# A change to a kernel

A Trainium2 kernel in raw Bass. Each change is traced through the code before it is run; then its result is given, and at the end why.

## The inputs

From the reference program:

~~~python
D_MODEL = 1024
BATCH = 1
SEQ = 1024
DEPTH = 2
DEC_BATCH = 8
DEC_SEQ = 4
PAST_LEN = 2048
PAGE_SIZE = 128
HEAD_DIM = 64
SSD_HEADS = 8
SSD_INNER = SSD_HEADS * HEAD_DIM
SSD_GROUPS = 2
SSD_STATE = 64
SSD_CONV_W = 4
SSD_CONV_DIM = SSD_INNER + 2 * SSD_GROUPS * SSD_STATE
SSD_CHUNK = 128
ATT_HEADS = 4
ATT_WIDTH = ATT_HEADS * HEAD_DIM
IDX_HEADS = 4
IDX_DIM = 64
TOPK_MAX = 256
Q_BLOCK = 128
ROPE_THETA = 10000.0
CC_GROUPS = 4
CC_WIDTH = CC_GROUPS * HEAD_DIM
CC_CONV_W = 31
MIX_WIDTH = SSD_INNER + ATT_WIDTH + CC_WIDTH
D_FF = 2816
FFN_CONV_W = 3
ALPHA = (2 * DEPTH) ** 0.25
BETA = (8 * DEPTH) ** -0.25
EPS = 1e-5
IN_SIZES = (SSD_INNER, SSD_CONV_DIM, SSD_HEADS,
            ATT_WIDTH, ATT_WIDTH, ATT_WIDTH,
            IDX_HEADS * IDX_DIM, IDX_DIM, IDX_HEADS,
            2 * CC_WIDTH)
D_IN = sum(IN_SIZES)
kernel_name = 'hybrid_ssd_dsa_conformer_decoder_step'
~~~

The reference program's inputs, by name, type and shape:

~~~text
x_prompt: float32 [1, 1024, 1024]
x_sample: float32 [8, 4, 1024]
cache_k: float32 [160, 2, 128, 4, 64]
cache_v: float32 [160, 2, 128, 4, 64]
cache_kidx: float32 [160, 2, 128, 64]
page_table: int32 [8, 16]
state_ssm: float32 [8, 2, 8, 64, 64]
state_ssd_conv: float32 [8, 2, 3, 768]
state_cc_conv: float32 [8, 2, 30, 256]
state_ffn_conv: float32 [8, 2, 2, 5632]
ln0_g: float32 [1024]
ln0_b: float32 [1024]
w_in: float32 [2, 1024, 2892]
ssd_conv_w: float32 [2, 4, 768]
ssd_conv_b: float32 [2, 768]
ssd_dt_bias: float32 [2, 8]
ssd_a_log: float32 [2, 8]
ssd_d: float32 [2, 8]
ssd_norm_g: float32 [2, 512]
cc_conv_w: float32 [2, 31, 256]
cc_conv_b: float32 [2, 256]
cc_ln_g: float32 [2, 256]
cc_ln_b: float32 [2, 256]
w_out: float32 [2, 1024, 1024]
ln1_g: float32 [2, 1024]
ln1_b: float32 [2, 1024]
ffn_w_up: float32 [2, 1024, 5632]
ffn_conv_w: float32 [2, 3, 5632]
ffn_conv_b: float32 [2, 5632]
ffn_w_down: float32 [2, 2816, 1024]
ln2_g: float32 [2, 1024]
ln2_b: float32 [2, 1024]
~~~

## The kernel

This version passes the check below. Parts that the changes do not touch are left out, as marked.

~~~python
from contextlib import ExitStack
import numpy as np
import concourse.bass as bass
from concourse import mybir
F32 = mybir.dt.float32
I32 = mybir.dt.int32
BF16 = mybir.dt.bfloat16
F16 = mybir.dt.float16
F32R = mybir.dt.float32r
ALU = mybir.AluOpType
ACT = mybir.ActivationFunctionType
AX = mybir.AxisListType
D_MODEL, SEQ, DEPTH, DEC_BATCH, DEC_SEQ, PAST_LEN, PAGE = 1024, 1024, 2, 8, 4, 2048, 128
# ... lines 14 to 17 left out
CC_WIDTH, CC_W, D_FF, FFN_W = 256, 31, 2816, 3
ALPHA, EPS = (2 * DEPTH) ** 0.25, 1e-5
P = 128
NS = DEC_BATCH * DEC_SEQ
TOK = SEQ + NS
KT = D_MODEL // P
PAGES = PAST_LEN // PAGE
NCHUNK = SEQ // P
FF = D_FF // P
# ... lines 27 to 31 left out
QUARTERS = 4
QKEYS = PAST_LEN // QUARTERS
THIRD = TOK // 3
COLS = [(0, 512), (512, 512), (SEQ, NS)]
T_KI, T_QI, T_XBC, T_GATE, T_GLU, T_Z, T_K, T_Q, T_V = 0, 1, 3, 9, 11, 13, 17, 19, 21
# ... lines 37 to 46 left out
V_LN1G, V_LN1B, V_LN2G, V_LN2B = _cols(KT), _cols(KT), _cols(KT), _cols(KT)
V_FFW, V_FFB = _cols(2 * FF * FFN_W), _cols(2 * FF)
V_ALOG, V_DTB = _cols(SSD_HEADS), _cols(1)
NVEC = _at
CONSTS = {}
# ... lines 52 to 64 left out
SLOT = KT * P
NSLOT = 4
ROWS = DEC_BATCH * 16
JOBS = [("in", T_KI), ("in", T_QI), ("dup",), ("rotdup",), ("turn",), ("in", T_QI + 1), ("rot", T_QI), ("rot", T_QI + 1)]
N_IDX = len(JOBS)
for _j in range(T_XBC, N_IN):
    if _j == T_V:
        JOBS.append(("mean", "cc"))
    if _j == T_V + 1:
        JOBS.append(("var", "cc"))
    JOBS.append(("in", _j))
    if _j - 1 in (T_K, T_K + 1, T_Q, T_Q + 1):
# ... lines 77 to 84 stand in the diff
    JOBS += [("up", _i) for _i in range(_up, _end)] + [("down", _g, _j) for _j in range(KT)]
    _up = _end
JOB = {name: n for n, name in enumerate(JOBS)}
STREAM = DEC_BATCH * PAGES // 4
LOADS = [("in", _j) for _j in range(T_XBC)] + [("kidx", _g) for _g in range(STREAM)]
LOADS += [("in", _j) for _j in range(T_XBC, N_IN)]
QUADS = DEC_BATCH // 4
LOADS += [(_k, _g) for _k in ("key", "value") for _g in range(STREAM)]
LOADS += [n for n in JOBS if n[0] in ("out", "up", "down")]
SLOTS, ARRIVED = {}, {}
_sum = [0] * NSLOT
for _n, _name in enumerate(LOADS):
    SLOTS[_name] = _n % NSLOT
# ... lines 98 to 104 stand in the diff
SCORED = [(i, h) for i in range(2, NCHUNK) for h in range(IDX_HEADS)]
CHUNKS = [(c * P, P) for c in range(NCHUNK)] + [(SEQ, NS)]
NORM_SKIP = {"cc": 0, "rms": 1}
NORM_ORDER = {"cc": 1, "rms": 2}
LN_FIRST = {"ln0": 0, "ln1": 0, "ln2": THIRDS}
IDX_SCALE, ATT_SCALE = HEAD ** -0.5, HEAD ** -0.5
WORK_SIZE = 25584
def build(nc, xT, w_in, w_out, w_up, w_down, vec, ln0, const, pages, cache_k, cache_v, cache_kidx,
          ssm_in, ssd_in, cc_in, ffn_in, yT, kT_out, v_out, ki_out, ssm_p, ssm_s, ssd_out, cc_out, ffn_out):
    ctx = ExitStack()
    with ctx:
        def sb(name, shape, dt=F32):
            return ctx.enter_context(nc.sbuf_tensor(name, shape, dt))
        def sem(name):
            return ctx.enter_context(nc.semaphore(name))
# ... lines 120 to 123 left out
        X, X_PARTS = sb_twice("X", [P, KT, TOK])
        MIX, MIX_PARTS = sb_twice("MIX", [P, KT, TOK])
        VEC = sb("VEC", [P, NVEC])
# ... lines 127 to 130 left out
        MEAN = {256: sb("MEAN256", [P, P]), 512: sb("MEAN512", [P, P]), 1024: sb("MEAN1024", [P, P])}
        EPSC = sb("EPSC", [P, 1])
        EXPA = sb("EXPA", [P, SSD_HEADS])
        RING, RING_PARTS = sb_twice("RING", [P, NSLOT, SLOT])
        WHIGH_PLAIN, WHIGH = sb_twice("WHIGH", [P, 2, SLOT])
        WORK, WORK_PARTS = sb_twice("WORK", [P, WORK_SIZE])
        PS = ctx.enter_context(nc.psum_tensor("PS", [P, 8 * 512], F32))
        def c(name, rows=P):
            at, w = CONSTS[name]
# ... lines 140 to 142 left out
        at = [0]
        def view(*dims, parts=False):
            n = int(np.prod(dims))
            a = (WORK_PARTS if parts else WORK)[:, at[0]:at[0] + n]
            at[0] += n
            assert at[0] <= WORK_SIZE, at[0]
            if len(dims) == 2:
                return a.rearrange("p (a b) -> p a b", a=dims[0])
            if len(dims) == 3:
                return a.rearrange("p (a b c) -> p a b c", a=dims[0], b=dims[1])
            return a
# ... lines 154 to 159 left out
        QI = view(2, TOK)
# ... lines 161 to 172 left out
        FOUND, TRIED, GREATER, SIGN, RANK, NEED, CUT = (view(NSETS) for _ in range(7))
# ... lines 174 to 178 left out
        at[0] = xbc_at
# ... lines 180 to 182 left out
        at[0] = rest
        CC = view(2, CC_LEN)
        at[0] = qi_at
# ... lines 186 to 189 left out
        at[0] = rest
        RELU = view(SKEYS)
        at[0] = xbc_at
# ... lines 193 to 201 left out
        at[0] = qi_at
# ... lines 203 to 210 left out
        at[0] = rest
# ... lines 212 to 219 left out
        at[0] = xbc_at
# ... lines 221 to 223 left out
        REPQ = view(QUADS, P)
        SMAXES, SMAX = view(QUADS, QUARTERS + 1), view(QUADS)
        SSUMS, SSUM = view(QUADS, 2), view(QUADS)
        assert at[0] <= kept
        at[0] = qi_at
        PRT = view(PAGES + 1, P)
        OUTS = view(QUADS, 256)
        assert at[0] <= common
# ... lines 232 to 237 stand in the diff
        HIDH = view(NHID, TOK, parts=True)
        hid_at = at[0]
# ... lines 240 to 247 stand in the diff
            return ring(name)[:, 0:1024].rearrange("p (j n) -> p j n", j=4)
        const_loaded, set_up, cleared, engines_done, acked = (sem(n) for n in (
            "const_loaded", "set_up", "cleared", "engines_done", "acked"))
        x_loaded, vector_first_step = [sem(f"x_loaded{t}") for t in range(THIRDS)], sem("vector_first_step")
        stage_done = sem("stage_done")
        full = [sem("bank_set_full0"), sem("bank_set_full1")]
        free = [sem("bank_set_free0"), sem("bank_set_free1")]
        loaded = [sem(f"slot_loaded{s}") for s in range(NSLOT)]
        vec_loaded, hist_loaded, stored = sem("vec_loaded"), sem("hist_loaded"), sem("stored")
        vector_step, scalar_step, pool_step = sem("vector_step"), sem("scalar_step"), sem("pool_step")
        hist_set, saved, conv_done, silu_done, cc_ready = (sem(n) for n in (
            "history_set", "states_saved", "conv_done", "silu_done", "cc_ready"))
        soft_v, soft_a = sem("softplus_by_vector"), sem("softplus_by_scalar")
        ln_ready, ln_sq, ln_used, ln_std, ln_mul, ln_out = (sem(n) for n in (
            "norm_ready", "norm_squared", "norm_squares_used", "norm_rstd", "norm_scaled", "norm_out"))
        tot = {n: sem("third_" + n) for n in ("sum", "mean", "centred", "squared", "taken", "var", "rstd", "inverse",
                                              "scaled", "out")}
        idx_full, idx_relu, idx_added = sem("index_products"), sem("index_relu"), sem("index_added")
        tr_full, tr_copied, tr_used = sem("pages_turned"), sem("pages_copied"), sem("pages_used")
        v_used = sem("values_used")
        ssm_loaded = sem("ssm_loaded")
        k_turned, k_copied, k_used, k_fresh, k_kept = (sem(n) for n in (
            "keys_turned", "keys_copied", "keys_used", "fresh_keys_scored", "key_scores_kept"))
        ssd = {n: sem("ssd_" + n) for n in ("da", "cum", "seg", "ws", "turned", "taken", "scores", "sums", "decay",
                                            "weighed", "y", "h", "state", "masked", "first_group")}
        att = {n: sem("att_" + n) for n in ("scores", "inverted", "masked", "exp", "normed", "turned", "copied", "out",
                                            "out_read")}
# ... lines 275 to 280 stand in the diff
            "up_history", "up_convolved", "gate_done", "hidden_done", "ffn_state_saved"))
        layer_sems = range(stage_done.num, ffn_saved.num + 1)
        block = ctx.enter_context(nc.Block())
        def load_pages(eng, layer, name, pages_of_group):
# ... lines 285 to 287 left out
            for j in pages_of_group:
                at_page = 4 * g + j if kind == "kidx" else (4 * (g // PAGES) + j) * PAGES + g % PAGES
                page = eng.value_load(PT[0:1, at_page:at_page + 1], min_val=0, max_val=cache_k.shape[0] - 1)
                eng.dma_start(RING[:, SLOTS[name], j * w:(j + 1) * w], cache[page, layer, :, :]
                              ).then_inc(loaded[SLOTS[name]], 16)
        class Steps:
            def __init__(self, eng, s):
                self.eng, self.sem, self.n = eng, s, 0
# ... lines 296 to 301 left out
            def then_wait(self, ins):
                ins.then_inc(self.sem, 1)
                self.n += 1
                self.eng.wait_ge(self.sem, self.n)
        class Stages:
            def __init__(self, eng):
                self.eng, self.n = eng, 0
            def end(self):
                self.n += 1
                self.eng.drain().then_inc(stage_done, 1)
                self.eng.wait_ge(stage_done, 4 * self.n)
        def between_layers(eng):
            eng.drain().then_inc(engines_done, 1)
            eng.wait_ge(cleared, 1)
            eng.drain().then_inc(acked, 1)
# ... lines 317 to 321 left out
        def thirds(n):
            b = 3 * (n % 2) * 512
            return PS[:, b:b + 3 * 512].rearrange("p (a b) -> p a b", a=3)[:, :, 0:THIRD]
        def in_thirds(a):
# ... lines 326 to 337 stand in the diff
            eng.wait_ge(free[n % 2], n // 2 + 1)
        def samples(a, seg_len, first, n):
            return a.rearrange("p (b s) -> p b s", s=seg_len)[:, :, first:first + n]
# ... lines 341 to 344 left out
        def norm_tmp(name):
            if name == "cc":
                return [MIX[:, 4, :], MIX[:, 5, :]], CC[:, 0, 0:TOK]
            return [WORK[:, xbc_at:xbc_at + TOK], WORK[:, xbc_at + TOK:xbc_at + 2 * TOK]], WORK[:, qi_at:qi_at + TOK]
        def third_of(a, t):
            return a[..., t * THIRD:(t + 1) * THIRD]
# ... lines 351 to 357 stand in the diff
            return bank(7 if name == "ln1" else 3 + t, THIRD)
        def norm_width(name):
            return MEAN[{"cc": CC_WIDTH, "rms": SSD_INNER}[name]]
        @block.sync
        def _(sp):
            for t in range(THIRDS):
                sp.dma_start(third_of(X[:, :, :], t), third_of(xT, t)).then_inc(x_loaded[t], 16)
            for dst, src in ((LN0[:, :], ln0), (CONST[:, :], const), (PT[:, :], pages)):
                sp.dma_start(dst, src).then_inc(const_loaded, 16)
            sp.wait_ge(const_loaded, 48)
            with sp.Fori(0, DEPTH) as layer:
                sp.wait_ge(engines_done, 4)
                sp.drain()
                sp.sem_clear(layer_sems)
                sp.sem_clear(engines_done)
                sp.drain().then_inc(cleared, 1)
# ... lines 374 to 382 left out
                for n, name in enumerate(LOADS):
                    kind, slot = name[0], n % NSLOT
                    if name == ("kidx", 0):
                        sp.wait_ge(stage_done, 4 * 1)
                        store(ki_out[layer, :, :], KID[0:HEAD, :])
                    elif name == ("key", NSLOT):
                        sp.wait_ge(saved, 8)
                        store(ssd_out[layer, :, :, :], SSDO[:, :, :])
                        store(cc_out[layer, :, :, :], CCO[:, :, :])
                        sp.wait_ge(stage_done, 4 * 3)
                        sp.dma_start(HS[:, :, :, :], ssm_in[layer, :, :, :, :]).then_inc(ssm_loaded, 16)
                        for t in range(2):
                            store(kT_out[layer, t, :, :], KTL[:, t, :])
                        store(v_out[layer, 0:P, 0:NCHUNK, :], VTOK[:, 0:NCHUNK, :])
                        store(v_out[layer, 0:NS, NCHUNK, :], VTOK[0:NS, NCHUNK, :])
                    elif name == ("value", NSLOT):
                        sp.wait_ge(ssd["state"], NCHUNK)
# ... lines 400 to 407 stand in the diff
                        if old[0] in ("in", "out", "up", "down"):
                            await_full(sp, JOB[old])
                        elif old[0] == "value":
                            sp.wait_ge(v_used, old[1] + 1)
                        elif old[0] == "key":
                            sp.wait_ge(k_used, old[1] + 1)
                        else:
                            sp.wait_ge(tr_full, old[1] + 1)
                    if kind in ("kidx", "key", "value"):
                        load_pages(sp, layer, name, {"kidx": (0, 1), "key": (0, 1, 2, 3), "value": (0, 1, 2)}[kind])
# ... lines 418 to 424 stand in the diff
                        first, w = name[1] * FG * P, split_width(name) * P
                        sp.dma_start(RING[:, slot, 0:w], w_down[layer, name[2], :, first:first + w]
                                     ).then_inc(loaded[slot], 16)
                sp.wait_ge(ffn_saved, 2 * FF)
                store(ffn_out[layer, :, :, :], FFO[:, :, :])
                for t in range(THIRDS - 1):
                    sp.wait_ge(tot["out"], KT * (LN_FIRST["ln2"] + t + 1))
                    store(third_of(yT, t), third_of(X[:, :, :], t))
                sp.wait_ge(stored, 16 * 12)
                sp.wait_ge(stage_done, 4 * 6)
            store(third_of(yT, THIRDS - 1), third_of(X[:, :, :], THIRDS - 1))
            sp.wait_ge(stored, 16 * 13)
        @block.gpsimd
        def _(pool):
# ... lines 439 to 444 left out
            with pool.Fori(0, DEPTH) as layer:
# ... lines 446 to 464 left out
                for t in range(2):
                    await_freed(pool, JOB[("in", T_GLU + t)])
# ... lines 467 to 478 left out
                for n, (i, h) in enumerate(BLOCKS):
                    pool.wait_ge(att["inverted"], n + 1)
# ... lines 481 to 490 stand in the diff
                        pool.wait_ge(u_conv, i - 1)
                        pool.wait_ge(ffn_saved, i - 1)
# ... lines 493 to 499 stand in the diff
                        if i + 1 < 2 * FF:
                            set_history(i + 1)
                        await_freed(pool, JOB[name])
                        pool.tensor_copy(FFO[:, i, 0:FFN_H], U[:, i % 2, SEQ:SEQ + FFN_H])
# ... lines 504 to 510 stand in the diff
                        pool.wait_ge(hid_high, t + 1)
                        pool.tensor_tensor(HIDL[:, b, :], HID[:, b, :], HIDH[:, b, :].bitcast(F32), ALU.subtract).then_inc(hid_low, 1)
# ... lines 513 to 515 left out
        def _(pe):
            def product(n, stationary, moving, k_tiles):
                if n >= 2:
                    await_freed(pe, n - 2)
                for first, w in COLS:
                    for k in range(k_tiles):
                        mm = pe.matmul(job_psum(n, w, first=first), stationary(k), moving(k)[:, first:first + w],
                                       start=k == 0, stop=k == k_tiles - 1)
                mm.then_inc(full[n % 2], 1)
            def split_product(m, moving, await_moving=None):
# ... lines 526 to 532 stand in the diff
                    w = slice(k * P, (k + 1) * P)
                    wh, wl = WHIGH[:, m % 2, w], RING_PARTS[:, SLOTS[name], w]
                    xh, xl = moving(k)
                    for part, (a, x) in enumerate(((wh, xh), (wh, xl), (wl, xh))):
                        for third in range(3):
# ... lines 538 to 558 stand in the diff
                if name == "ln1" and t:
                    pe.wait_ge(tot["centred"], KT * q)
                pe.matmul(mean_bank(name, t), MEAN[D_MODEL][:, :], ln_total(name, t), start=True, stop=True
                          ).then_inc(tot["mean"], 1)
            def ln_var_of_sum(t):
                pe.wait_ge(tot["taken"], 7 * t + 7)
                if t:
                    pe.wait_ge(tot["rstd"], t)
                pe.matmul(var_bank("ln1", t), MEAN[D_MODEL][:, :], SUMSQ[:, t % 2, :], start=True, stop=True
                          ).then_inc(tot["var"], 1)
            def ln_var(name, t):
# ... lines 570 to 576 stand in the diff
                return ring(name).rearrange("p (k m) -> p k m", m=P)
            def norm_mean(name):
                tiles, n = NORM_TILES[name], JOB[("mean", name)]
                pe.wait_ge(cc_ready, 2)
                product(n, lambda k: norm_width(name)[:, :], lambda k: norm_src(name, k), tiles)
            def norm_var(name):
                tiles, base, n = NORM_TILES[name], NORM_BASE[name], JOB[("var", name)]
                if n >= 2:
                    await_freed(pe, n - 2)
                squares = norm_tmp(name)[0]
                for k in range(tiles):
# ... lines 588 to 591 left out
                    mm.then_inc(full[n % 2] if k == tiles - 1 else ln_used, 1)
# ... lines 593 to 598 left out
            with pe.Fori(0, DEPTH) as layer:
# ... lines 600 to 739 left out
                def open_chunk(ch):
                    first, L = CHUNKS[ch]
                    cols, rows, last = slice(first, first + L), slice(0, L), ch == NCHUNK
# ... lines 743 to 772 left out
                def close_chunk(ch):
                    first, L = CHUNKS[ch]
                    rows, last = slice(0, L), ch == NCHUNK
# ... lines 776 to 929 left out
                stage.end()
                def mixed(k):
# ... lines 932 to 946 stand in the diff
                up_third(1, 0)
                ln_var_of_sum(2)
# ... lines 949 to 955 stand in the diff
                    else:
                        first = name[1] * FG
                        split_product(m, lambda k: (HIDH[:, (first + k) % NHID, :], HIDL[:, (first + k) % NHID, :]),
                                      lambda k: pe.wait_ge(hid_low, first + k + 1))
                for t in range(THIRDS):
                    ln_mean("ln2", t)
# ... lines 962 to 965 left out
        def _(act):
            def copy(dst, src):
                return act.activation(dst, src, ACT.Copy)
            def high_part(m):
                name = SPLIT[m]
                if m >= 2:
                    await_full(act, JOB[SPLIT[m - 2]])
                act.wait_ge(loaded[SLOTS[name]], ARRIVED[name])
                w = split_width(name) * P
                copy(WHIGH[:, m % 2, 0:w], ring(name)[:, 0:w]).then_inc(w_high, 1)
            def norm_squares(name):
                tiles, base = NORM_TILES[name], NORM_BASE[name]
                squares = norm_tmp(name)[0]
                mean = ("mean", name) in JOB
                for k in range(tiles):
                    if mean and k == tiles - 1:
                        await_freed(act, JOB[("mean", name)])
# ... lines 983 to 986 left out
                    act.activation(squares[k % 2], norm_src(name, k), ACT.Square).then_inc(ln_sq, 1)
            def ln_squares(name, t, ks):
                q = LN_FIRST[name] + t
                for k in ks:
# ... lines 991 to 1003 stand in the diff
                act.activation(RSTD[:, t, :], var_bank(name, t), ACT.Sqrt, bias=EPSC[:, :]).then_inc(tot["rstd"], 1)
            def ln_out_parts(name, t, ks, gcol, bcol, params, high=None):
                q = LN_FIRST[name] + t
                for k in ks:
                    act.wait_ge(tot["scaled"], KT * q + k + 1)
                    src, bias, scale = ln_src(name, k, t), params[:, bcol + k:bcol + k + 1], params[:, gcol + k:gcol + k + 1]
                    if high is not None:
                        act.activation(third_of(high[:, k, :], t), src, ACT.Identity, bias=bias, scale=scale
                                       ).then_inc(in_high, 1)
                    act.activation(third_of(X[:, k, :], t), src, ACT.Identity, bias=bias, scale=scale
                                   ).then_inc(tot["out"], 1)
# ... lines 1015 to 1025 stand in the diff
                tiles, base, n = NORM_TILES[name], NORM_BASE[name], JOB[("var", name)]
                rstd = norm_tmp(name)[1]
                await_full(act, n)
                if name == "cc":
                    act.wait_ge(saved, 8)
                act.activation(rstd, job_psum(n), ACT.Sqrt, bias=EPSC[:, :]).then_inc(free[n % 2], 1)
                for k in range(tiles):
# ... lines 1033 to 1035 left out
                    act.activation(dst[:, k, :], norm_src(name, k), func, bias=bias, scale=scale).then_inc(ln_out, 1)
# ... lines 1037 to 1039 left out
            with act.Fori(0, DEPTH) as layer:
# ... lines 1041 to 1052 left out
                def project(n):
# ... lines 1054 to 1079 left out
                    else:
                        dst = (T0 if j == T_KI else QI[:, j - T_QI, :] if j < T_XBC
# ... lines 1082 to 1173 left out
                def copy_sample(m):
# ... lines 1175 to 1177 left out
                    if m < 2 * QUARTERS:
                        quad, q = divmod(m, QUARTERS)
                        dst = PRT[:, 4 * q:4 * q + 4, quad * 64:quad * 64 + 64]
# ... lines 1181 to 1187 left out
                for p in range(len(BLOCKS) // 2 + 1):
# ... lines 1189 to 1196 left out
                    if p >= 11:
                        for g in range(5 * (p - 11), min(5 * (p - 11) + 5, STREAM - NSLOT)):
                            act.wait_ge(v_used, g + 1)
                            load_pages(act, layer, ("value", g + NSLOT), (3,))
                    if p >= 1:
# ... lines 1202 to 1230 stand in the diff
                def silu_gate(j):
                    act.wait_ge(u_conv, 2 * j + 1)
                    if j >= 1:
# ... lines 1234 to 1240 stand in the diff
                        await_full(act, n)
                        act.wait_ge(u_hist, i + 1)
                        u, ps = U[:, i % 2, :], thirds(n)
                        copy(u[:, FFN_H:FFN_H + 2 * THIRD].rearrange("p (a b) -> p a b", a=2), ps[:, 0:2, :])
                        copy(u[:, FFN_H + 2 * THIRD:FFN_S0], ps[:, 2, 0:SEQ - 2 * THIRD])
                        copy(samples(u[:, FFN_S0:], FFN_SEG, FFN_H, DEC_SEQ), by_sample(ps[:, 2, SEQ - 2 * THIRD:])
                             ).then_inc(free[n % 2], 1)
# ... lines 1248 to 1251 left out
                    if name[0] == "up" and i % 2:
                        t = i // 2
                        act.wait_ge(hid_done, t + 1)
                        copy(HIDH[:, t % NHID, :], HID[:, t % NHID, :]).then_inc(hid_high, 1)
# ... lines 1256 to 1258 left out
        def _(dve):
            def norm_centre(name):
                n, tiles = JOB[("mean", name)], NORM_TILES[name]
# ... lines 1262 to 1266 left out
            def norm(name):
                tiles, rstd = NORM_TILES[name], norm_tmp(name)[1]
# ... lines 1269 to 1276 left out
            def add_up(total, first, own, k, following):
                ins = dve.tensor_tensor(total, first if k == 1 else total, following, ALU.add)
                if k == KT - 1:
                    ins.then_inc(tot["sum"], 1)
                else:
                    own.then_wait(ins)
            def ln_centre(name, t, k):
                q = LN_FIRST[name] + t
                if k == 0:
                    dve.wait_ge(tot["mean"], q + 1)
                s = ln_src(name, k, t)
                dve.tensor_tensor(s, s, mean_bank(name, t), ALU.subtract).then_inc(tot["centred"], 1)
            def ln_inverse(name, t):
                q = LN_FIRST[name] + t
                dve.wait_ge(tot["rstd"], q + 1)
                dve.reciprocal(RSTD[:, t, :], RSTD[:, t, :]).then_inc(tot["inverse"], 1)
                dve.wait_ge(tot["inverse"], q + 1)
            def ln_scale(name, t, k):
                s = ln_src(name, k, t)
                dve.tensor_tensor(s, s, RSTD[:, t, :], ALU.mult).then_inc(tot["scaled"], 1)
            def ln_all(name):
# ... lines 1298 to 1310 stand in the diff
                for k in range(1, KT):
                    add_up(ln_total("ln0", t), ln_src("ln0", 0, t), first_steps, k, ln_src("ln0", k, t))
            dve.wait_ge(const_loaded, 48)
            ln_all("ln0")
            with dve.Fori(0, DEPTH) as layer:
# ... lines 1316 to 1472 left out
                def choose():
# ... lines 1474 to 1510 left out
                    for x, j in sets:
                        last = dve.tensor_scalar(x, x, SIGN[:, j:j + 1], None, ALU.mult)
# ... lines 1513 to 1521 left out
                    for x, j in sets:
                        last = dve.tensor_scalar(x, x, SIGN[:, j:j + 1], None, ALU.mult)
# ... lines 1524 to 1574 left out
                for ch, (first, L) in enumerate(CHUNKS):
                    cols, rows, last = slice(first, first + L), slice(0, L), ch == NCHUNK
# ... lines 1577 to 1661 left out
                def select_quarter(q):
                    src = c("quarter").rearrange("p (b x) -> p b x", x=16)
                    dst = REPQ.rearrange("p q (b x) -> p (q b) x", x=32)[:, :, 0:16]
# ... lines 1665 to 1698 left out
                step.then_wait(dve.tensor_reduce(SSUM, SSUMS, AX.X, ALU.add))
# ... lines 1700 to 1706 left out
                for quad in range(QUADS):
                    for h in range(ATT_HEADS):
                        r, t = slice((h % 2) * HEAD, (h % 2) * HEAD + HEAD), h // 2
                        src = bank(4, 512, r)[:, (2 * quad + t) * P:(2 * quad + t + 1) * P].rearrange("p (b x) -> p b x", x=32)
# ... lines 1711 to 1728 stand in the diff
                        dve.wait_ge(tot["taken"], 7 * t + k - 1)
                    dve.tensor_tensor(SUMSQ[:, t % 2, :], SQUARES[:, 0, :] if k == 1 else SUMSQ[:, t % 2, :],
                                      SQUARES[:, k % 2, :], ALU.add).then_inc(tot["taken"], 1)
                def ln1_third(t):
                    for k in range(KT):
                        ln_centre("ln1", t, k)
# ... lines 1735 to 1742 left out
                    for k in range(KT + 2):
                        if k < KT:
                            ln_scale("ln1", t, k)
                            yield
# ... lines 1747 to 1774 stand in the diff
                        i, t = name[1], name[1] // 2
                        await_freed(dve, n)
                        if i % 2 == 0 and i:
# ... lines 1778 to 1783 left out
                        if t >= NHID:
                            await_full(dve, JOB[("down", (t - NHID) // FG, KT - 1)])
# ... lines 1786 to 1810 left out
                                    dve.tensor_tensor(total, total, ln_src("ln2", j, t), ALU.add).then_inc(tot["sum"], 1)
                ln_all("ln2")
                stage.end()
def _constants():
    a = np.zeros((P, NCONST), np.float32)
    def put(name, x):
        at, w = CONSTS[name]
# ... lines 1818 to 1840 left out
    part = t % QUARTERS
# ... lines 1842 to 1866 left out
def kernel(**inputs):
# ... lines 1868 to 1876 left out
    up = a["ffn_w_up"].reshape(DEPTH, D_MODEL, 2 * FF, P)[:, :, order].reshape(DEPTH, D_MODEL, 2 * D_FF)
# ... lines 1878 to 1949 left out
~~~

## The check

Each version is built for the chip and then run in the instruction-level simulator with its race detector on. The run must end, and the outputs must be finite and agree with the reference within bounds. A version can fail by a data race, a semaphore race, a deadlock, NaN or inf, wrong values, a read of memory that it has not written, or a refusal by the build. The simulator fills memory that was never written with NaN and refuses most reads of bytes that still belong to an earlier tile. The race detector takes semaphore waits and drains, with what follows from them, as order. Queue order serves between TensorE's matmuls and transposes, except in the row-tile case below; on another engine it does not order a compute instruction's write after an earlier compute instruction's read, whatever the distance. It also counts as data races, when nothing orders them, two engines on one PSUM bank and 32-partition quadrant, reads included; two matmuls from different row tiles of one tiling mode into one bank and quadrant; and two Pool instructions in which different Q7 cores both read or both write the same 16 partitions, the cores being counted from each operand's start partition. A wait on an engine's compute instruction covers its earlier compute instructions. Most reads of SBUF or PSUM bytes last written under another tensor's name are refused, padding included.

## Change 1, to the kernel above

~~~diff
--- before.py
+++ after.py
@@ -77,8 +77,10 @@
         JOBS.append(("rot", _j - 1))
 N_A = len(JOBS)
 JOBS.append(("var", "rms"))
-THIRDS = 3
-JOBS += [("out", _t, _j) for _t in range(THIRDS) for _j in range(KT)]
+THIRDS, WHOLE = 3, 2
+BY_THIRD = range(WHOLE, KT)
+JOBS += [("out", _j) for _j in range(WHOLE)]
+JOBS += [("third", _t, _j) for _t in range(THIRDS) for _j in BY_THIRD]
 _up = 0
 for _g in range(GROUPS):
     _end = min(2 * FG * (_g + 1) + 2, 2 * FF)
@@ -98,7 +100,6 @@
     _sum[_n % NSLOT] += 64 if _name[0] in ("kidx", "key", "value") else 16
     ARRIVED[_name] = _sum[_n % NSLOT]
 SPLIT = [n for n in JOBS if n[0] in ("out", "up", "down")]
-N_OUT = THIRDS * KT
 NORM_TILES = {"cc": 2, "rms": 4}
 NORM_BASE = {"cc": 0, "rms": 2}
 BLOCKS = [(i, h) for i in range(NCHUNK) for h in range(ATT_HEADS)]
@@ -232,6 +233,7 @@
         at[0] = 0
         HIGH = view(KT, TOK, parts=True)
         FFO = view(2 * FF, FFN_H * (1 + DEC_BATCH))
+        u_at = at[0]
         U = view(2, FFN_LEN)
         FACC = view(2, FFN_LEN)
         GATE = view(FFN_LEN)
@@ -240,8 +242,19 @@
         HID = view(NHID, TOK)
         at[0] = hid_at
         HIDL = view(NHID, TOK, parts=True)
-        at[0] = WORK_SIZE - 3 * TOK
-        TOTAL, SQUARES, SUMSQ, RSTD = view(2, THIRD), view(2, THIRD), view(2, THIRD), view(THIRDS, THIRD)
+        at[0] = WORK_SIZE - 10 * THIRD
+        ln_at = at[0]
+        TOTAL, SQUARES, SUMSQ, RSTD = view(THIRDS, THIRD), view(2, THIRD), view(2, THIRD), view(THIRDS, THIRD)
+        at[0] = ln_at + THIRDS * THIRD
+        FOUR_SQUARES = view(4, THIRD)
+        at[0] = u_at
+        n_by_third = len(BY_THIRD)
+        WOUT_HIGH = view(n_by_third, SLOT, parts=True)
+        wout_at = at[0]
+        WOUT = view(n_by_third, SLOT)
+        at[0] = wout_at
+        WOUT_LOW = view(n_by_third, SLOT, parts=True)
+        assert at[0] <= ln_at
         def ring(name):
             return RING[:, SLOTS[name], :]
         def cache_page(name):
@@ -275,6 +288,8 @@
         smp = {n: sem("sample_" + n) for n in ("swap", "q", "w", "wmat", "products", "relu", "scores", "kq", "repq",
                                                "chosen", "added", "max", "exp", "turned", "copied", "weighed", "outs",
                                                "out")}
+        wout_loaded = [sem(f"w_out_loaded{j}") for j in BY_THIRD]
+        first_low, wout_high, wout_low = sem("first_weights_low"), sem("w_out_high"), sem("w_out_low")
         w_high, w_low, in_high, in_low, hid_high, hid_low = (sem(n) for n in (
             "weights_high", "weights_low", "input_high", "input_low", "hidden_high", "hidden_low"))
         u_hist, u_conv, gate_done, hid_done, ffn_saved = (sem(n) for n in (
@@ -326,12 +341,12 @@
             return a.rearrange("p (a b) -> p a b", a=3)
         def split_width(name):
             return min(FG, FF - name[1] * FG) if name[0] == "down" else KT
-        def low_part(eng, m):
+        def low_part(eng, m, done):
             w = split_width(SPLIT[m]) * P
             eng.wait_ge(w_high, m + 1)
             raw = ring(SPLIT[m])[:, 0:w]
             low = RING_PARTS[:, SLOTS[SPLIT[m]], 0:w]
-            eng.tensor_tensor(low, raw, WHIGH[:, m % 2, 0:w].bitcast(F32), ALU.subtract).then_inc(w_low, 1)
+            eng.tensor_tensor(low, raw, WHIGH[:, m % 2, 0:w].bitcast(F32), ALU.subtract).then_inc(done, 1)
         def await_full(eng, n):
             eng.wait_ge(full[n % 2], n // 2 + 1)
         def await_freed(eng, n):
@@ -351,7 +366,7 @@
         def ln_src(name, k, t):
             return third_of((MIX if name == "ln2" else X)[:, k, :], t)
         def ln_total(name, t):
-            return {"ln0": third_of(WORK[:, 0:TOK], t), "ln1": TOTAL[:, t % 2, :], "ln2": third_of(GATE[:, 0:TOK], t)}[name]
+            return {"ln0": third_of(WORK[:, 0:TOK], t), "ln1": TOTAL[:, t, :], "ln2": third_of(GATE[:, 0:TOK], t)}[name]
         def mean_bank(name, t):
             return bank(6 if name == "ln1" else t, THIRD)
         def var_bank(name, t):
@@ -400,8 +415,10 @@
                         store(ssm_p[layer, :, :, :], HP[:, :, :])
                         sp.wait_ge(ssd["state"], NCHUNK + 1)
                         store(ssm_s[layer, :, :, :, :], HS[:, :, :, :])
-                    if name == ("out", 0, NSLOT):
+                    if name == ("up", NSLOT - WHOLE):
                         sp.wait_ge(stage_done, 4 * 5)
+                        for i, j in enumerate(BY_THIRD):
+                            sp.dma_start(WOUT[:, i, :], w_out[layer, j, :, :]).then_inc(wout_loaded[i], 16)
                         sp.dma_start(FFO[:, :, FFN_H:], ffn_in[layer, :, :, :]).then_inc(hist_loaded, 16)
                     if n >= NSLOT:
                         old = LOADS[n - NSLOT]
@@ -418,7 +435,7 @@
                     elif kind == "in":
                         sp.dma_start(RING[:, slot, 0:KT * P], w_in[layer, name[1], :, :]).then_inc(loaded[slot], 16)
                     elif kind == "out":
-                        sp.dma_start(RING[:, slot, 0:KT * P], w_out[layer, name[2], :, :]).then_inc(loaded[slot], 16)
+                        sp.dma_start(RING[:, slot, 0:KT * P], w_out[layer, name[1], :, :]).then_inc(loaded[slot], 16)
                     elif kind == "up":
                         sp.dma_start(RING[:, slot, 0:KT * P], w_up[layer, name[1], :, :]).then_inc(loaded[slot], 16)
                     else:
@@ -481,10 +498,11 @@
                     s = SC[n % 4][:, 0:(i + 1) * P]
                     pool.tensor_scalar(s, s, RSUM[:, n:n + 1], 1.0, ALU.mult, ALU.mult).then_inc(att["normed"], 1)
                 stage.end()
+                for m in range(WHOLE, WHOLE + 2):
+                    low_part(pool, m, w_low)
+                await_full(pool, JOB[("third", THIRDS - 1, KT - 1)])
                 for b in range(2):
                     pool.memset(U[:, b, 0:FFN_H], 0.0)
-                for m in range(N_OUT + 2):
-                    low_part(pool, m)
                 pool.wait_ge(hist_loaded, 48)
                 def set_history(i):
                     if i >= 2:
@@ -493,7 +511,7 @@
                     pool.tensor_copy(samples(U[:, i % 2, FFN_S0:], FFN_SEG, 0, FFN_H),
                                      by_sample(FFO[:, i, FFN_H:], FFN_H)).then_inc(u_hist, 1)
                 set_history(0)
-                for m in range(N_OUT, len(SPLIT)):
+                for m in range(WHOLE, len(SPLIT)):
                     name = SPLIT[m]
                     if name[0] == "up":
                         i = name[1]
@@ -504,7 +522,7 @@
                         pool.tensor_copy(by_sample(FFO[:, i, FFN_H:], FFN_H),
                                          samples(U[:, i % 2, FFN_S0:], FFN_SEG, DEC_SEQ, FFN_H)).then_inc(ffn_saved, 1)
                     if m + 2 < len(SPLIT):
-                        low_part(pool, m + 2)
+                        low_part(pool, m + 2, w_low)
                     if name[0] == "up" and i % 2:
                         t = i // 2
                         b = t % NHID
@@ -526,7 +544,7 @@
                 name = SPLIT[m]
                 n, tiles = JOB[name], split_width(name)
                 await_freed(pe, n - 2)
-                pe.wait_ge(w_low, m + 1)
+                pe.wait_ge(*((first_low, m + 1) if m < WHOLE else (w_low, m + 1 - WHOLE)))
                 for k in range(tiles):
                     if await_moving is not None:
                         await_moving(k)
@@ -538,21 +556,17 @@
                             mm = pe.matmul(thirds(n)[:, third, :], a, x[:, third * THIRD:(third + 1) * THIRD],
                                            start=k == 0 and part == 0, stop=k == tiles - 1 and part == 2)
                 mm.then_inc(full[n % 2], 1)
-            def split_third(m, t, moving, await_moving, last):
-                name = SPLIT[m]
-                n, tiles = JOB[name], split_width(name)
+            def split_third(n, dst, wh, wl, moving, t, await_moving=None):
                 await_freed(pe, n - 2)
-                pe.wait_ge(w_low, m + 1)
-                for k in range(tiles):
-                    await_moving(k)
+                for k in range(KT):
+                    if await_moving is not None:
+                        await_moving(k)
                     w = slice(k * P, (k + 1) * P)
-                    wh, wl = WHIGH[:, m % 2, w], RING_PARTS[:, SLOTS[name], w]
                     xh, xl = moving(k)
                     for part, (a, x) in enumerate(((wh, xh), (wh, xl), (wl, xh))):
-                        mm = pe.matmul(thirds(n)[:, 0 if name[0] == "out" else t, :], a, third_of(x, t),
-                                       start=k == 0 and part == 0, stop=k == tiles - 1 and part == 2)
-                if last:
-                    mm.then_inc(full[n % 2], 1)
+                        mm = pe.matmul(dst, a[:, w], third_of(x, t), start=k == 0 and part == 0,
+                                       stop=k == KT - 1 and part == 2)
+                return mm
             def ln_mean(name, t):
                 q = LN_FIRST[name] + t
                 pe.wait_ge(tot["sum"], q + 1)
@@ -570,7 +584,7 @@
                 q = LN_FIRST[name] + t
                 for k in range(KT):
                     pe.wait_ge(tot["squared"], KT * q + k + 1)
-                    pe.matmul(var_bank(name, t), MEAN[D_MODEL][:, :], SQUARES[:, k % 2, :], start=k == 0, stop=k == KT - 1
+                    pe.matmul(var_bank(name, t), MEAN[D_MODEL][:, :], FOUR_SQUARES[:, k % 4, :], start=k == 0, stop=k == KT - 1
                               ).then_inc(tot["taken"] if k < KT - 1 else tot["var"], 1)
             def weights(name):
                 pe.wait_ge(loaded[SLOTS[name]], ARRIVED[name])
@@ -932,15 +946,25 @@
                     return HIGH[:, k, :], MIX_PARTS[:, k, :]
                 def normed(k):
                     return HIGH[:, k, :], X_PARTS[:, k, :]
-                for m in range(N_OUT):
-                    t, j = SPLIT[m][1:]
-                    split_third(m, t, mixed, lambda k: pe.wait_ge(in_low, k + 1 if t == 0 else KT + 2 * k + t), True)
-                    if t and j == 1:
-                        ln_mean("ln1", t - 1)
-                    if t and j == 4:
-                        ln_var_of_sum(t - 1)
+                for m in range(WHOLE):
+                    split_product(m, mixed, lambda k: pe.wait_ge(in_low, k + 1))
+                for t in range(THIRDS):
+                    for i, j in enumerate(BY_THIRD):
+                        n = JOB[("third", t, j)]
+                        pe.wait_ge(wout_low, i + 1)
+                        split_third(n, thirds(n)[:, 0, :], WOUT_HIGH[:, i, :], WOUT_LOW[:, i, :], mixed, t
+                                    ).then_inc(full[n % 2], 1)
+                        if t and i == 0:
+                            ln_mean("ln1", t - 1)
+                        if t and i == 2:
+                            ln_var_of_sum(t - 1)
                 def up_third(u, t):
-                    split_third(N_OUT + u, t, normed, lambda k: pe.wait_ge(in_low, N_OUT + KT * t + k + 1), t == THIRDS - 1)
+                    name, n = ("up", u), JOB[("up", u)]
+                    pe.wait_ge(w_low, u + 1)
+                    mm = split_third(n, thirds(n)[:, t, :], WHIGH[:, (WHOLE + u) % 2, :], RING_PARTS[:, SLOTS[name], :], normed, t,
+                                     lambda k: pe.wait_ge(in_low, KT + KT * t + k + 1))
+                    if t == THIRDS - 1:
+                        mm.then_inc(full[n % 2], 1)
                 up_third(0, 0)
                 ln_mean("ln1", 2)
                 up_third(0, 1)
@@ -949,7 +973,7 @@
                 up_third(1, 1)
                 up_third(0, 2)
                 up_third(1, 2)
-                for m in range(N_OUT + 2, len(SPLIT)):
+                for m in range(WHOLE + 2, len(SPLIT)):
                     name = SPLIT[m]
                     if name[0] == "up":
                         split_product(m, normed)
@@ -991,13 +1015,15 @@
                     act.wait_ge(tot["centred"], KT * q + k + 1)
                     if name == "ln1":
                         used = {0: 7 * q - 1, 1: 7 * q, 2: 7 * q + 1}.get(k, 7 * q + max(k - 2, 1))
+                        dst = SQUARES[:, k % 2, :]
                     else:
-                        used = 7 * q + max(k - 1, 0)
-                        if k == 1 and t:
+                        used = 7 * q + k - 3 if k >= 4 or t else 0
+                        dst = FOUR_SQUARES[:, k % 4, :]
+                        if k == 3 and t:
                             act.wait_ge(tot["var"], q)
                     if used > 0:
                         act.wait_ge(tot["taken"], used)
-                    act.activation(SQUARES[:, k % 2, :], ln_src(name, k, t), ACT.Square).then_inc(tot["squared"], 1)
+                    act.activation(dst, ln_src(name, k, t), ACT.Square).then_inc(tot["squared"], 1)
             def ln_rstd(name, t):
                 q = LN_FIRST[name] + t
                 act.wait_ge(tot["var"], q + 1)
@@ -1015,11 +1041,9 @@
             def ln_all(name, gcol, bcol, params):
                 for t in range(THIRDS):
                     ln_squares(name, t, range(KT))
-                    if t:
-                        ln_rstd(name, t - 1)
-                        ln_out_parts(name, t - 1, range(KT), gcol, bcol, params)
-                ln_rstd(name, THIRDS - 1)
-                ln_out_parts(name, THIRDS - 1, range(KT), gcol, bcol, params)
+                for t in range(THIRDS):
+                    ln_rstd(name, t)
+                    ln_out_parts(name, t, range(KT), gcol, bcol, params)
             def norm(name, func, gcol, bcol, dst, params=VEC):
                 if name != "cc":
                     norm_squares(name)
@@ -1202,29 +1226,22 @@
                         copy_turned(2 * p - 2)
                         copy_turned(2 * p - 1)
                 stage.end()
+                def ln1_outs(t, ks):
+                    ln_out_parts("ln1", t, ks, V_LN1G, V_LN1B, VEC, HIGH)
                 high_part(0)
                 for k in range(KT):
-                    copy(third_of(HIGH[:, k, :], 0), third_of(MIX[:, k, :], 0)).then_inc(in_high, 1)
-                high_part(1)
-                def ln1_outs(t, ks):
-                    ln_out_parts("ln1", t, ks, V_LN1G, V_LN1B, VEC, HIGH)
-                def high_input(t, k):
-                    copy(third_of(HIGH[:, k, :], t), third_of(MIX[:, k, :], t)).then_inc(in_high, 1)
-                for m in range(N_OUT):
-                    t, j = SPLIT[m][1:]
-                    if t == 0:
-                        high_input(1, j)
-                        high_input(2, j)
-                    high_part(m + 2)
-                    if t >= 1 and j in (2, 3, 4):
-                        ln_squares("ln1", t - 1, {2: range(0, 4), 3: range(4, 6), 4: range(6, 8)}[j])
-                    if t >= 1 and j == 5:
-                        ln_rstd("ln1", t - 1)
-                    if t >= 1 and j in (6, 7):
-                        ln1_outs(t - 1, range(0, 3) if j == 6 else range(3, 6))
-                    if t == 2 and j == 0:
-                        ln1_outs(0, range(6, 8))
-                ln1_outs(1, range(6, 8))
+                    copy(HIGH[:, k, :], MIX[:, k, :]).then_inc(in_high, 1)
+                    if k == 1:
+                        high_part(1)
+                for i in range(len(BY_THIRD)):
+                    act.wait_ge(wout_loaded[i], 16)
+                    copy(WOUT_HIGH[:, i, :], WOUT[:, i, :]).then_inc(wout_high, 1)
+                for m in range(WHOLE, WHOLE + 2):
+                    high_part(m)
+                for t in range(1, THIRDS):
+                    ln_squares("ln1", t - 1, range(KT))
+                    ln_rstd("ln1", t - 1)
+                    ln1_outs(t - 1, range(KT))
                 ln_squares("ln1", 2, range(KT))
                 ln_rstd("ln1", 2)
                 ln1_outs(2, range(KT))
@@ -1234,7 +1251,7 @@
                         act.wait_ge(hid_done, j)
                     act.activation(GATE[:, 0:FFN_LEN - FFN_H], FACC[:, 0, 0:FFN_LEN - FFN_H], ACT.Silu,
                                    bias=v(V_FFB + 2 * j)).then_inc(gate_done, 1)
-                for m in range(N_OUT, len(SPLIT)):
+                for m in range(WHOLE, len(SPLIT)):
                     name = SPLIT[m]
                     n, i = JOB[name], name[1]
                     if name[0] == "up":
@@ -1298,13 +1315,10 @@
                 for t in range(THIRDS):
                     for k in range(KT):
                         ln_centre(name, t, k)
-                    if t:
-                        ln_inverse(name, t - 1)
-                        for k in range(KT):
-                            ln_scale(name, t - 1, k)
-                ln_inverse(name, THIRDS - 1)
-                for k in range(KT):
-                    ln_scale(name, THIRDS - 1, k)
+                for t in range(THIRDS):
+                    ln_inverse(name, t)
+                    for k in range(KT):
+                        ln_scale(name, t, k)
             first_steps = Steps(dve, vector_first_step)
             for t in range(THIRDS):
                 dve.wait_ge(x_loaded[t], 16)
@@ -1711,18 +1725,21 @@
                         dve.tensor_copy(by_sample(MIX[r, 4 + t, SEQ + 16 * quad:SEQ + 16 * quad + 16]),
                                         src[:, :, h * DEC_SEQ:(h + 1) * DEC_SEQ])
                 stage.end()
-                def low_input(t, k):
-                    dve.wait_ge(in_high, KT * t + k + 1 if t == 0 else KT + 2 * k + t)
-                    dve.tensor_tensor(third_of(MIX_PARTS[:, k, :], t), third_of(MIX[:, k, :], t),
-                                      third_of(HIGH[:, k, :], t).bitcast(F32), ALU.subtract).then_inc(in_low, 1)
+                def low_input(k):
+                    dve.wait_ge(in_high, k + 1)
+                    dve.tensor_tensor(MIX_PARTS[:, k, :], MIX[:, k, :], HIGH[:, k, :].bitcast(F32),
+                                      ALU.subtract).then_inc(in_low, 1)
                 def low_x(t, k):
-                    dve.wait_ge(in_high, N_OUT + KT * t + k + 1)
+                    dve.wait_ge(in_high, KT + KT * t + k + 1)
                     dve.wait_ge(tot["out"], KT * t + k + 1)
                     x = third_of(X[:, k, :], t)
                     dve.tensor_tensor(third_of(X_PARTS[:, k, :], t), x, third_of(HIGH[:, k, :], t).bitcast(F32),
                                       ALU.subtract).then_inc(in_low, 1)
+                low_part(dve, 0, first_low)
                 for k in range(KT):
-                    low_input(0, k)
+                    low_input(k)
+                    if k == 2:
+                        low_part(dve, 1, first_low)
                 def add_square(t, k):
                     dve.wait_ge(tot["squared"], KT * t + k + 1)
                     if k > 1:
@@ -1747,28 +1764,40 @@
                         if k >= 2:
                             low_x(t, k - 2)
                             yield
+                def add_residual(n, x, product):
+                    dve.scalar_tensor_tensor(out=x, in0=x, scalar=ALPHA, in1=product, op0=ALU.mult, op1=ALU.add
+                                             ).then_inc(free[n % 2], 1)
+                for i in range(len(BY_THIRD)):
+                    if i == 0:
+                        n = JOB[("out", 0)]
+                        await_full(dve, n)
+                        add_residual(n, in_thirds(X[:, 0, :]), thirds(n))
+                    dve.wait_ge(wout_high, i + 1)
+                    dve.tensor_tensor(WOUT_LOW[:, i, :], WOUT[:, i, :], WOUT_HIGH[:, i, :].bitcast(F32), ALU.subtract
+                                      ).then_inc(wout_low, 1)
+                n = JOB[("out", 1)]
+                await_full(dve, n)
+                add_residual(n, in_thirds(X[:, 1, :]), thirds(n))
+                await_freed(dve, n)
+                await_freed(dve, n - 1)
+                step.then_wait(dve.tensor_tensor(TOTAL.rearrange("p a b -> p (a b)"), X[:, 0, :], X[:, 1, :], ALU.add))
                 for t in range(THIRDS):
                     normed = ln1_third(t - 1) if t else iter(())
-                    for j in range(KT):
-                        n = JOB[("out", t, j)]
+                    for i, j in enumerate(BY_THIRD):
+                        n = JOB[("third", t, j)]
                         await_full(dve, n)
                         x = third_of(X[:, j, :], t)
-                        dve.scalar_tensor_tensor(out=x, in0=x, scalar=ALPHA, in1=thirds(n)[:, 0, :],
-                                                 op0=ALU.mult, op1=ALU.add).then_inc(free[n % 2], 1)
+                        add_residual(n, x, thirds(n)[:, 0, :])
                         await_freed(dve, n)
-                        if j:
-                            add_up(ln_total("ln1", t), third_of(X[:, 0, :], t), step, j, x)
-                        if t == 0:
-                            low_input(1, j)
-                            low_input(2, j)
-                        for _ in range({1: 5, 2: 5, 3: 5, 5: 3, 6: 6, 7: 8}.get(j, 0)):
+                        add_up(ln_total("ln1", t), None, step, j, x)
+                        for _ in range((7, 8, 0, 3, 6, 8)[i]):
                             next(normed, None)
                     for _ in normed:
                         pass
                 for _ in ln1_third(THIRDS - 1):
                     pass
                 wide = FFN_LEN - FFN_H
-                for m in range(N_OUT, len(SPLIT)):
+                for m in range(WHOLE, len(SPLIT)):
                     name = SPLIT[m]
                     n = JOB[name]
                     if name[0] == "up":
~~~

### Trace

1. Hunks in order.
- JOBS: `("out", _j)` for j 0..1, then `("third", _t, _j)` for 3 x 6; `N_OUT` goes.
- Views: `ln_at`, TOTAL with three thirds, `FOUR_SQUARES`, `WOUT`, `WOUT_HIGH`, `WOUT_LOW` over the U/FACC/GATE/HID range.
- Semaphores: six `wout_loaded`, `first_low`, `wout_high`, `wout_low`.
- `low_part` takes `done`; `ln_total("ln1")` uses TOTAL[t].
- sync: six w_out loads at `("up", 2)`; the "out" index becomes name[1].
- Pool: low parts for m = 2, 3, then a wait on the last third job, then the U memset.
- PE: `split_product` wait, `split_third`, `ln_var` with k % 4, new loops.
- ACT: squares, `ln_all` order, HIGH copies, WOUT_HIGH copies.
- DVE: `ln_all` order, `low_input`, `first_low`, `add_residual`, `add_up`.

2. Job counts. THIRD = 1056/3 = 352. The old list had 24 out jobs, the new one 2 + 18 = 20, so parity is unchanged for later jobs. SPLIT and LOADS filter on out/up/down, so "third" jobs have no slot. SPLIT[0..1] = out 0, 1 and SPLIT[2] = ("up", 0). WHIGH index m % 2 gives up 0 buffer 0.

3. Space. WORK_SIZE 25584; ln_at = 25584 - 3520 = 22064. TOTAL 22064..23120, SQUARES ..23824, SUMSQ ..24528, RSTD ..25584, which fits exactly. FOUR_SQUARES is 23120..24528, equal to SQUARES + SUMSQ, apart from RSTD. HIGH takes 8448 floats. FFO is 44 x FFN_H x 9, with FFN_H = 2 by the three-tap width: 792. So u_at is 9240. WOUT_HIGH takes 6 x 1024 = 6144, to 15384; WOUT to 21528, below 22064. WOUT_LOW lies over WOUT, as the ring's low part does.

4. HID and TOTAL. Do later U, HID or HIDH reach 22064? The old end was 25584 - 3168 = 22416, with 9 x 352 floats used. The old TOTAL was 2, SQUARES 2, SUMSQ 2, RSTD 3, so the base moved down by 352. U, FACC and GATE take 5 x FFN_LEN, FFN_LEN about 2 + 1024 + 8 x 6 = 1074, so 5370, to 14610. HIDH and HID take 2 x NHID x 1056. NHID is left out. With NHID 3 the end is 20946, with 4 it is 23058. Even if HID reached TOTAL, HID is first written by up jobs after `for _ in ln1_third(THIRDS - 1)` on DVE, and SQUARES is free by then; the ln2 use of RSTD and squares comes after the last down job. The one doubtful overlap cannot be formed from the printed lines.

5. WOUT load. sync reaches `("up", 2)` at SPLIT index 4. LOADS order around it is out 0, out 1, up 0, up 1, up 2. Before this change the stage-5 wait stood at the fifth split load, and NSLOT - WHOLE = 2 keeps that place. The earlier four are ring loads only. WORK is free after `stage_done` 20. WOUT loads come before any await on `old`, and old for up 2 is LOADS[n-4] = ("out", 0), so `await_full(sp, JOB[old])` works on a kept name. For up 3 old is ("out", 1), for up 4 up 0. At n of out 0 old is a value group. No deadlock: PE for out 0 needs only slots 0..3. hist_loaded still reaches its 48 from the unseen two others plus this one.

6. Previous layer. FFO and WOUT are loaded after stage 5 of this layer, and the stage barrier orders all four engines. Is ring slot data of w_out parity affected? No, `ARRIVED` is recomputed; if the total per slot changes, the readers use it and `loaded` lies in `layer_sems` cleared per layer. The new semaphores stand between `stage_done` and `ffn_saved`: wout_loaded and the rest are created after smp and before `ffn_saved`, so they are cleared. Semaphore numbers: the printed ones, 113, plus 9, remain below the 256 on the core, of which some are reserved.

7. WHIGH. ACT `high_part(0)`, HIGH copies, `high_part(1)` after k == 1. Then six WOUT_HIGH copies, then high_part(2), which waits `await_full(act, JOB[("out", 0)])`. PE for out 0 waits first_low 1 and in_low 1..8. DVE does low_part(0) (w_high >= 1), low_input 0..2, low_part(1) (w_high >= 2), which needs high_part(1) only, then low_input 3..7. ACT finishes all HIGH copies without waiting on DVE. Closed by order: no cycle.

8. Low parts on two engines. DVE handles m = 0, 1 on `first_low`; Pool m = 2.. on `w_low`. Pool's m = 2 waits w_high 3, PE's up 0 waits `w_low, u + 1` = 1, up 1 waits 2. For m >= 2 split_product waits m + 1 - 2; m = 4 waits 3. In Pool's loop m from 2 calls low_part(m + 2), the fifth SPLIT entry is the third low. Consistent. WHIGH write for m = 4 by ACT awaits full of SPLIT[2] = up 0; does it also cover Pool's read of WHIGH for m = 2? PE waited w_low before that full. For m = 2 versus DVE's read of WHIGH[0], PE out 0 waited first_low 1. Closed.

9. In-place low part in RING: sync reload of slot 0 waits full of out 0; PE waited first_low. Raw bytes were read by ACT before w_high. Closed.

10. PE thirds. `split_product(m)` for n = JOB out 0 awaits freed n - 2 (`free` count of the var rms group predecessors), as before. For third (0, 2): n = out 0 + 2, awaits freed out 0, which DVE gives in `add_residual` under i == 0. DVE order: out 0 residual, then wout_high 1, low 0, ..., low 5, then out 1. PE's third (0,2) waits wout_low 1; third (0,3) awaits freed out 1, which DVE gives after low 5, depending on PE's earlier out 0 and out 1 and on ACT's six copies, depending on loads. No cycle. Banks: thirds use b = 0..2 or 3..5; third jobs write bank 0 or 3. ln1 mean and var use 6 and 7.

11. `wout_low` is one semaphore with increments from DVE only and waits i + 1: single stream. DVE writes WOUT_LOW over WOUT, raw read by ACT for WOUT_HIGH: ordered by `wout_high`. DVE read and write in the same instruction. The operand is a parts view read by PE as F32R, as WHIGH is.

12. First sum. DVE waits await_freed(n), await_freed(n - 1), completing both residuals, then writes TOTAL as [P, 1056] from X[:, 0, :] and X[:, 1, :]. TOTAL "p a b -> p (a b)" is contiguous. `step.then_wait` orders it. Then `add_up(total, None, step, j, x)` with j = 2..7: k == 1 never occurs, so `total + x`. At j = 7 tot["sum"] is incremented once per third. Does TOTAL[t] get overwritten while being read? No, three slots. Old WORK contents there from the previous stage end at stage 5.

13. MIX overwritten? low_input writes MIX_PARTS over MIX after in_high k + 1, where ACT has read it. Good. in_low total 8, then low_x waits in_high 8 + 8t + k + 1: ACT in_high from ln1 outs starts at 9. PE waits in_low 8 + 8t + k + 1. But HIGH is both the mixed input's high part and ln1's output: ACT writes third t - 1 of HIGH[:, k] in ln1_outs while PE may still read?

14. That hazard: HIGH third 0 is read by PE's out 0, out 1 (whole) and third (0, *). ln1_outs(0) waits tot["scaled"] >= k + 1, DVE scaled after tot mean, PE's ln_mean("ln1", 0), issued after third (1, 2), after all third 0 matmuls. Wait on a later PE instruction covers earlier ones. X_PARTS is not MIX. Closed.

15. Ln1 generator draws. ln1_third(t-1) yields: 8 centre steps with squares (the old draws 5+5+5 = 15 through j = 3, then none at 4, then 3, 6, 8: sum 32). New (7, 8, 0, 3, 6, 8) at j = 2..7 also sums to 32, the first two giving 15. The first draw happens at j = 2 of third t after await_full of third (t, 2); `dve.wait_ge(tot["mean"])` needs ln_mean(t - 1), issued right after that job on PE, with sum t already given. Closed.

16. Var and inverse. After j = 3, squares through 7 are in; ACT squares ("ln1", t-1, all) wait centred and taken. `ln_var_of_sum(t - 1)` comes after third (t, 4), waiting taken 7t. Does DVE need PE beyond (t, 4) before giving taken 7? DVE's 15 draws come at j = 2, 3, before it blocks on j = 4's full. Do 15 draws cover all adds? The draw sequence of centres and adds is partly left out but its total was 15 before the same pause. PE third (t, 4) awaits freed (t, 2), given before the draws; (t, 5) awaits freed (t, 3), also given before the second draws. Then ln_inverse waits tot["rstd"] from ACT, which runs ln_rstd after squares with nothing else in between. No cycle: at draws after j = 5, PE has issued (t, 5) after var.

17. ACT blocking. ACT before ln1 runs high_part(2) and high_part(3), waiting full out 0, out 1 and slots loaded for up 0, up 1; these loads wait only on old value groups. Fine. Are mean bank 6 rewrites guarded? `if name == "ln1" and t: wait centred KT*q` stays.

18. Squares in ln1: `used` for ln1 unchanged; SQUARES has the same two slots. For ln0/ln2: FOUR_SQUARES k % 4. With 7 taken and 1 var per third: writing k >= 4 in third q reuses k - 4, whose read is the (k - 4 + 1)-th taken, 7q + k - 3. Right. For k = 0..2, t > 0: reuse of k + 4 of the previous third, needing 7(q-1) + k + 5 = 7q + k - 2. The code waits 7q + k - 3.

19. Is that one short? Previous third, k' = 4: its taken count is 7(q-1) + 5 = 7q - 2. For k = 0: used = 7q - 3. 20. Rechecking the count. PE: `then_inc(tot["taken"] if k < KT - 1 else tot["var"], 1)`, so in ln0 (q = 0) k' = 4 gives taken 5. ACT at t = 1, q = 1, k = 0 computes `used = 7 * q + k - 3` = 4, and writes FOUR_SQUARES slot 0, which k' = 4 last filled. Slot 1 (k' = 5, taken 6) is written after taken 5, slot 2 (k' = 6, taken 7) after 6. k = 3 is right through `tot["var"]` >= 1. For ln2, q = 4, k = 0: 25 awaited, 26 needed. The old formula gave 7q for k = 0, k' = 6: exact.

21. Does another wait close it? ACT also waits `tot["centred"]`, whose DVE subtract waits `tot["mean"], q + 1`. That covers the variance matmuls only if PE issues ln_mean(t) after ln_var(t - 1). The ln2 mean loop is printed; the variance calls are in left-out lines. If they form a loop of their own, as the explicit old `tot["var"]` wait suggests, the mean precedes them and nothing covers k' = 4. Squares k = 7 of the former third waited only taken 7q - 3, the same value.

22. DVE `ln_all`: centres of all thirds, then inverses; mean banks 0..2 and var banks 3..5 are distinct, RSTD has three slots. Pool's memset of U waits the last third job full, which covers WOUT reads by PE. HID, FACC and GATE come after DVE has seen that job.

23. The forecast is a data race between ACT's Square write into FOUR_SQUARES and the PE variance matmul still reading it, first in ln0 at the second third. The only doubt is the left-out order of PE's mean and variance calls. Everything else traced closes.

Verdict before the run: it fails with a data race (chance of passing: 14 in 100).

### Result

The version failed with a data race.

~~~text
RaceCondition: Single-core race (core 0)
WRITE(WORK) without proper synchronization with prior op READ(WORK) which is PE instruction #8, but this WRITE is only synchronized with PE instructions through #7.
Prior Instruction I-6252 :  PE Matmult wait:S[third_squared]>=5 out=[dt.float32@PS_set+1536:[[4096, 128], [1, 352]]] in=[dt.float32@WORK_set+23120:[[25584, 128], [1, 352]], dt.float32@MEAN1024_set:[[128, 128], [1, 128]]] start_tensor_calc=False stop_tensor_calc=False tile_size=(128, 128) tile_position=(0, 0)  update:S[third_taken]++1
Current Instruction I-15153 : ACT Activation wait:S[third_taken]>=4 out=[dt.float32@WORK_set+23120:[[25584, 128], [1, 352]]] in=[dt.float32@X_set+352:[[8448, 128], [1, 352]], 0, 1, 0] func=ActivationFunctionType.Square  update:S[third_squared]++1
Prior Instruction Traceback:
  File
~~~

## Trying a fix

Step 20 found it. `third_squared` >= 5 marks the matmul as k' = 4, PE #8 after three means; ACT's `third_taken` >= 4 reaches only #7. WORK+23120 is slot 0, X+352 is third 1. For k = 0..2 in later thirds the wait must be `7 * q + k - 2`.

~~~diff
--- before.py
+++ after.py
@@ -1018,5 +1018,5 @@
                         dst = SQUARES[:, k % 2, :]
                     else:
-                        used = 7 * q + k - 3 if k >= 4 or t else 0
+                        used = 7 * q + k - (2 if t and k < 3 else 3) if k >= 4 or t else 0
                         dst = FOUR_SQUARES[:, k % 4, :]
                         if k == 3 and t:
~~~

For t > 0, k = 0, 1, 2 now await 7q - 2, 7q - 1 and 7q, the reads of k' = 4, 5, 6; k = 3 keeps its `tot["var"]` wait and k >= 4 its exact count. All 7q increments depend only on squares already issued, so no cycle arises. No space changes. The remaining risk is a later fault, in the thirds, weights or ln2, that the early stop hid. Chance of passing: 85 in 100.

The patched version passed the check.

The pass shows that the waits of the patch suffice; the order of the left-out variance calls stays inferred, and the patched version was not run on a chip. "the wait must be" is too strong: a `tot["var"]` wait at k = 0 would also order the writes. The patch cures the fault, adding no more order than needed. It takes back no part of the change.

## Why change 1 failed

A slot may be rewritten once the matmul that reads it has reported, and that count has to be derived anew when the buffer's depth changes. With two slots, k = 0 awaited the whole former third's `taken`, 7q, and k = 1 its `var`; four slots moved both reuses. The Trainium skill's architecture overview says that engines run in parallel and order only through semaphores, so a chip could sum a wrong square.

The trace in hindsight. The forecast was right, and steps 18 to 20 decided it; recounted, they hold. Step 21 rested on left-out lines for the order of means and variances. The message's #8 and #7 fit means first, 3 + 5 and 3 + 4.

Step 4 left the size of `NHID` open and step 3 took FFN_H as 2. In step 9, "slot 0" can only be read as the slot of `("out", 0)`, because `N_IN`, on which its number depends, is left out. Steps 5 and 16 also lean on unprinted lines; the patched version keeps those places unchanged and passed, so no second fault showed.

To carry over. When the depth of a rotating buffer changes, work out anew which read last used the slot that each write takes, and make the write wait for that read or for something ordered after it. Where reads are counted per group, do this both within a group and across its boundary, since a read that increments another semaphore shifts the count there.
